# A change to a kernel

A Trainium2 kernel in Tile for eight cores. Each change is traced through the code before it is run; then its result is given, and at the end why.

## The inputs

From the reference program:

~~~python
D_MODEL = 1024
BATCH = 1
SEQ = 2048
DEPTH = 2
HEAD_DIM = 64
MIX_WIDTH = D_MODEL
A_HEADS = MIX_WIDTH // 2 // HEAD_DIM
A_PATTERNS = ((128, 1), (512, 4), (2048, 16))
B_HEADS = MIX_WIDTH // 2 // (2 * HEAD_DIM)
C_HEADS = MIX_WIDTH // HEAD_DIM
C_KV_HEADS = C_HEADS // 4
C_HALF_WINDOW = 128
Q_BLOCK = 128
A_WIDTH = A_HEADS * HEAD_DIM
B_QK_WIDTH = B_HEADS * 2 * HEAD_DIM
B_V_WIDTH = B_HEADS * 2 * HEAD_DIM
EVEN_IN = 3 * A_WIDTH + 2 * B_QK_WIDTH + B_V_WIDTH + MIX_WIDTH
C_KV_WIDTH = C_KV_HEADS * HEAD_DIM
ODD_IN = MIX_WIDTH + 2 * C_KV_WIDTH + MIX_WIDTH
EPS = 1e-6
NEG_INF = -1e30
kernel_name = "hybrid_dilated_diff_swa_encoder"
_drawn_inputs = setup_float32
def setup_float32(seed: int = 0) -> dict:
    key = jax.random.key(0)
    ks = jax.random.split(key, 16)
    n_even = (DEPTH + 1) // 2
    n_odd = DEPTH // 2
    def nrm(k, shape, scale):
        return jax.random.normal(k, shape, jnp.float32) * scale
    return {
        "x": nrm(ks[0], (BATCH, SEQ, D_MODEL), 1.0),
        "c": nrm(ks[1], (BATCH, D_MODEL), 1.0),
        "ada_w": nrm(ks[2], (DEPTH, D_MODEL, 3 * D_MODEL), 0.5 * D_MODEL ** -0.5),
        "ada_b": nrm(ks[3], (DEPTH, 3 * D_MODEL), 0.02),
        "norm_g": 1.0 + nrm(ks[4], (DEPTH, D_MODEL), 0.05),
        "ab_w_in": nrm(ks[5], (n_even, D_MODEL, EVEN_IN), D_MODEL ** -0.5),
        "ab_w_out": nrm(ks[6], (n_even, MIX_WIDTH, D_MODEL), MIX_WIDTH ** -0.5),
        "diff_lq1": nrm(ks[7], (n_even, HEAD_DIM), 0.1),
        "diff_lk1": nrm(ks[8], (n_even, HEAD_DIM), 0.1),
        "diff_lq2": nrm(ks[9], (n_even, HEAD_DIM), 0.1),
        "diff_lk2": nrm(ks[10], (n_even, HEAD_DIM), 0.1),
        "diff_subln_g": 1.0 + nrm(ks[11], (n_even, 2 * HEAD_DIM), 0.05),
        "c_w_in": nrm(ks[12], (n_odd, D_MODEL, ODD_IN), D_MODEL ** -0.5),
        "c_w_out": nrm(ks[13], (n_odd, MIX_WIDTH, D_MODEL), MIX_WIDTH ** -0.5),
        "c_sink": nrm(ks[14], (n_odd, C_HEADS), 1.0),
        "final_g": 1.0 + nrm(ks[15], (D_MODEL,), 0.05),
    }
def setup_float32(seed=0):
    import zlib
    import numpy as np
    out = dict(_drawn_inputs(seed))
    spreads = {}
    factors = {'ada_b': 4.138,
     'norm_g': 5.104,
     'diff_lq1': 64.0,
     'diff_lk1': 64.0,
     'diff_lq2': 8.0,
     'diff_lk2': 8.0,
     'diff_subln_g': 8.0,
     'c_sink': 7.19}
    for name, (base, spread) in spreads.items():
        noise = np.random.default_rng([zlib.crc32(name.encode()), seed]).standard_normal(out[name].shape)
        drawn = base * np.exp(spread * noise) if base else spread * noise
        out[name] = __import__('jax').numpy.asarray(drawn.astype(out[name].dtype))
    for name, factor in factors.items():
        out[name] = (out[name] * factor).astype(out[name].dtype)
    return out
def setup_inputs():
    return {k: jnp.asarray(v).astype(jnp.bfloat16) for k, v in setup_float32(0).items()}
~~~

## The kernel

This version passes the check below.

~~~python
import numpy as np
import concourse.bass as bass
from concourse import mybir
from concourse.kernels.custom_comms.mesh import (
    tile_mesh_allgather_device,
    tile_mesh_alltoall_device,
)
GROUPS = [list(range(8))]
F32 = mybir.dt.float32
F16 = mybir.dt.float16
BF16 = mybir.dt.bfloat16
I32 = mybir.dt.int32
AF = mybir.ActivationFunctionType
ALU = mybir.AluOpType
AX = mybir.AxisListType
EPS = 1e-6
BIG = 1e30
def input_shard_spec():
    core = ("core_a", "core_b", "hbm")
    return {"ada_w": (None, None, core), "ada_b": (None, core)}
def core_table():
    t = np.zeros((8, 128, 8), np.float32)
    for p in range(8):
        sa = 2.0 ** -(p + 1)
        sb = 2.0 ** (-2.0 * (p // 2 + 1))
        t[p, :, 0] = sa
        t[p, :, 1] = sb
        t[p, :64, 2] = 0.125 / sa
        t[p, 64:, 2] = 0.125
        t[p, :, 3] = BIG if p == 0 else 0.0
        t[p, :, 4] = BIG if p == 7 else 0.0
    return t.reshape(8 * 128, 8)
C_SLOPES = [float(2.0 ** (-(h + 1) / 2.0)) for h in range(16)]
def c_table():
    t = np.zeros((128, 8), np.float32)
    for c in range(8):
        gp, r = c // 4, c % 4
        t[:64, c] = 0.125 / C_SLOPES[8 * gp + r]
        t[64:, c] = 0.125 / C_SLOPES[8 * gp + 4 + r]
    return t
def dist_b_table():
    p = np.arange(128)[:, None]
    j = np.arange(4096)[None, :]
    return np.abs(2048 + p - j).astype(np.float16)
def aug_table():
    pos = np.arange(2048, dtype=np.float32)
    t = np.zeros((8, 4, 3, 2048), np.float32)
    for p in range(8):
        sb = 2.0 ** (-2.0 * (p // 2 + 1))
        t[p, 2, 0] = pos * sb
        t[p, 3, 0] = 1.0
        for v, sgn in ((1, 1.0), (2, -1.0)):
            t[p, 0, v] = 1.0
            t[p, 1, v] = 1.0
            t[p, 2, v] = -sgn
            t[p, 3, v] = sgn * sb * pos
    return t.reshape(32, 3 * 2048).astype(np.float16)
BAND_COLS = {}
def band_table():
    p = np.arange(128)[:, None]
    cols = []
    at = 0
    def add(key, n, base, half, mult, lo=0, hi=None):
        nonlocal at
        j = np.arange(n)[None, :]
        d = np.abs(p + base - j).astype(np.float32)
        d = np.where(d <= half, d * mult, BIG).astype(np.float32)
        d[:, :lo] = BIG
        if hi is not None:
            d[:, hi:] = BIG
        cols.append(d)
        BAND_COLS[key] = (at, n)
        at += n
    for pi, mult in ((0, 1), (1, 4)):
        add((pi, "m"), 256, 64, 64, mult)
        add((pi, "f"), 256, 64, 64, mult, lo=64)
        add((pi, "l"), 256, 64, 64, mult, hi=192)
    add((2, "m"), 128, 0, 64, 16)
    add(("C", 0), 384, 128, 128, 1)
    add(("C", 1), 384, 128, 128, 1)
    return np.concatenate(cols, axis=1)
def kernel(tc, ins, outs):
    nc = tc.nc
    out = outs[0]
    pid = nc.partition_id()
    ctab_d = nc.inline_tensor(core_table(), name="core_tab")
    qtab_d = nc.inline_tensor(c_table(), name="q_tab")
    id_d = nc.inline_tensor(np.eye(128, dtype=np.float32), name="id_tab")
    import ml_dtypes
    distb_d = nc.inline_tensor(dist_b_table(), name="distb_tab")
    aug_d = nc.inline_tensor(aug_table(), name="aug_tab")
    corr_np = np.maximum(np.arange(128)[:, None] - np.arange(128)[None, :], 0).astype(np.float16)
    corr_d = nc.inline_tensor(corr_np, name="corr_tab")
    bands_np = band_table().astype(ml_dtypes.bfloat16)
    bands_d = nc.inline_tensor(bands_np, name="bands_tab")
    vd = nc.dram_tensor("va_lin", [2048 + 512, 64], F16)
    od = nc.dram_tensor("oa_lin", [2048, 3, 66], F32)
    from contextlib import ExitStack
    es = ExitStack()
    const = es.enter_context(tc.tile_pool(name="const", bufs=1))
    wpool = es.enter_context(tc.tile_pool(name="wpool", bufs=1))
    big = es.enter_context(tc.tile_pool(name="big", bufs=1))
    work = es.enter_context(tc.tile_pool(name="work", bufs=2))
    ps = ExitStack()
    def psum_pools(nS, nT, nO):
        mk = lambda name, n: ps.enter_context(tc.tile_pool(name=name, bufs=n, space=bass.MemoryType.PSUM))
        return mk("psS", nS), mk("psT", nT), mk("psO", nO)
    psS, psT, psO = psum_pools(2, 2, 2)
    flip = [0]
    def evac(out_ap, in_ap):
        flip[0] ^= 1
        if flip[0]:
            nc.vector.tensor_copy(out_ap, in_ap)
        else:
            nc.scalar.copy(out_ap, in_ap)
    xown = const.tile([128, 2, 1024], BF16, name="xown")
    nc.sync.dma_start(xown[:], ins["x"][0, bass.ds(pid * 256, 256), :].rearrange("(t p) d -> p t d", p=128))
    cT = const.tile([128, 8], BF16, name="cT")
    nc.scalar.dma_start(cT[:], ins["c"][0, :].rearrange("(k p) -> p k", p=128))
    idf = const.tile([128, 128], F32, name="idf")
    nc.scalar.dma_start(idf[:], id_d[:, :])
    ada0 = big.tile([128, 8, 384], BF16, name="ada0", tag="t5")
    nc.sync.dma_start(ada0[:], ins["ada_w"][0].rearrange("(k p) n -> p k n", p=128))
    adab = const.tile([128, 2, 3], BF16, name="adab")
    for l in range(2):
        nc.scalar.dma_start(adab[:, l, :], ins["ada_b"][l].rearrange("(j p) -> p j", p=128))
    ctab = const.tile([128, 8], F32, name="ctab")
    nc.sync.dma_start(ctab[:], ctab_d[bass.ds(pid * 128, 128), :])
    qtab = const.tile([128, 8], F32, name="qtab")
    nc.scalar.dma_start(qtab[:], qtab_d[:, :])
    ng = const.tile([128, 2, 8], BF16, name="ng")
    for l in range(2):
        nc.scalar.dma_start(ng[:, l, :], ins["norm_g"][l].rearrange("(k p) -> p k", p=128))
    id16 = const.tile([128, 128], F16, name="id16")
    nc.vector.tensor_copy(id16[:], idf[:])
    idb = const.tile([128, 128], BF16, name="idb")
    nc.vector.tensor_copy(idb[:], idf[:])
    ones16 = const.tile([128, 128], F16, name="ones16")
    nc.vector.memset(ones16[:], 1.0)
    mhalf = const.tile([128, 16], F32, name="mhalf")
    nc.gpsimd.memset(mhalf[:], -0.5)
    w0 = ins["ab_w_in"][0].rearrange("(k p) n -> p k n", p=128)
    wr = big.tile([128, 8, 448], BF16, name="wr", tag="wr")
    WR = ((0, (pid * 64, 64)), (64, (pid * 64 + 1536, 64)), (128, (pid * 64 + 512, 64)), (192, (pid * 64 + 2048, 64)), (256, (pid * 64 + 1024, 64)), (320, ((pid // 2) * 128 + 2560, 128)))
    def load_wr(i):
        o, (c0, n) = WR[i]
        nc.sync.dma_start(wr[:, :, o:o + n], w0[:, :, bass.ds(c0, n)])
    for i in range(3):
        load_wr(i)
    cth = const.tile([128, 8], F32, name="cth")
    nc.scalar.activation(cth[:], cT[:], AF.Tanh, scale=0.5)
    nc.vector.tensor_scalar(cth[:], cth[:], 1.0, 0.5, ALU.add, ALU.mult)
    nc.vector.tensor_tensor(cth[:], cth[:], cT[:], ALU.mult)
    cs = const.tile([128, 8, 2], F16, name="cs")
    nc.vector.tensor_copy(cs[:, :, 0], cth[:])
    nc.vector.tensor_tensor(cs[:, :, 1], cth[:], cs[:, :, 0], ALU.subtract)
    modA = const.tile([128, 2, 8], F32, name="modA")
    gate = [const.tile([128, 1024], F16, name=f"gate{l}") for l in range(2)]
    def mod_send(l, ada):
        mrow = const.tile([128, 3], F32, name=f"mrow{l}")
        mps = psO.tile([128, 512], F32, name="o")
        for j in range(3):
            for k in range(8):
                nc.tensor.matmul(mps[:, 2 * j:2 * j + 2], lhsT=ada[:, k, j * 128:(j + 1) * 128], rhs=cs[:, k, :], start=(k == 0), stop=(k == 7))
        mv = mps[:, 0:6].rearrange("p (j e) -> p j e", e=2)
        nc.vector.tensor_tensor(mrow[:], mv[:, :, 0], adab[:, l, :], ALU.add)
        nc.vector.tensor_tensor(mrow[:], mrow[:], mv[:, :, 1], ALU.add)
        mall = const.tile([128, 24], F32, name=f"mall{l}")
        tile_mesh_allgather_device(tc, mall[:].rearrange("p (r j) -> p r j", r=8), mrow[:], "R p f -> S p R f", replica_groups=GROUPS)
        return mrow, mall
    def mod_use(l, mall):
        nc.vector.scalar_tensor_tensor(modA[:, l, :], mall[:, 8:16], 1.0, ng[:, l, :], ALU.add, ALU.mult)
    def gate_use(l, mall):
        gps = psS.tile([128, 1024], F32, name="S")
        for hh in range(2):
            dgg = work.tile([128, 4, 128], F16, name="dgg", tag="SbA")
            nc.gpsimd.tensor_tensor(dgg[:], id16[:].unsqueeze(1).to_broadcast([128, 4, 128]), mall[:, 16 + hh * 4:20 + hh * 4].unsqueeze(2).to_broadcast([128, 4, 128]), ALU.mult)
            nc.tensor.matmul(gps[:, hh * 512:(hh + 1) * 512], lhsT=ones16[:], rhs=dgg[:].rearrange("p a b -> p (a b)"), start=True, stop=True)
        nc.scalar.copy(gate[l][:], gps[:])
    mrow0, mall0 = mod_send(0, ada0)
    nc.vector.tensor_copy(wr[0:1, 0, 192:193], mrow0[0:1, 0:1])
    for i in range(3, 6):
        load_wr(i)
    def rstd_from(dst, src, n, scale):
        nc.vector.tensor_scalar(dst, src, scale, EPS, ALU.mult, ALU.add)
        nc.gpsimd.tensor_tensor(dst, dst, mhalf[:, 0:n], ALU.pow)
    ss = const.tile([128, 2], F32, name="ss")
    rstd = const.tile([128, 2], F32, name="rstd")
    junk = work.tile([128, 2, 1024], BF16, name="junk", tag="PB", bufs=1)
    nc.scalar.activation(junk[:, 0, :], xown[:, 0, :], AF.Square, accum_out=ss[:, 0:1])
    nc.vector.tensor_tensor_reduce(junk[:, 1, :], xown[:, 1, :], xown[:, 1, :], 1.0, 0.0, ALU.mult, ALU.add, ss[:, 1:2])
    rstd_from(rstd[:], ss[:], 2, 1.0 / 1024)
    rhl = const.tile([128, 2, 2], F16, name="rhl")
    nc.vector.tensor_copy(rhl[:, 0, :], rstd[:])
    nc.vector.tensor_tensor(rhl[:, 1, :], rstd[:], rhl[:, 0, :], ALU.subtract)
    dg2 = work.tile([128, 2, 2, 128], F16, name="dg2", tag="SbA")
    for e in range(2):
        nc.vector.tensor_tensor(dg2[:, e, :, :], id16[:].unsqueeze(1).to_broadcast([128, 2, 128]), rhl[:, e, :].unsqueeze(2).to_broadcast([128, 2, 128]), ALU.mult)
    rp = psO.tile([128, 512], F32, name="o")
    for e in range(2):
        nc.tensor.matmul(rp[:, 0:256], lhsT=ones16[:], rhs=dg2[:, e, :, :].rearrange("p a b -> p (a b)"), start=(e == 0), stop=(e == 1))
    rb = const.tile([128, 256], F32, name="rb")
    nc.scalar.copy(rb[:], rp[:, 0:256])
    hs = const.tile([128, 2, 8, 128], F16, name="hs")
    hA = [big.tile([128, 8, 8, 128], F16, name=f"hA{t}", tag=f"hT{t}") for t in range(2)]
    xh = []
    for tt in range(2):
        tp = psT.tile([128, 1024], BF16, name="T")
        for c in range(8):
            nc.tensor.transpose(tp[:, c * 128:(c + 1) * 128], xown[:, tt, c * 128:(c + 1) * 128], idb[:])
        xh_ = work.tile([128, 8, 128], F32, name="xh", tag="SbA")
        nc.vector.tensor_tensor(xh_[:], tp[:].rearrange("p (c i) -> p c i", c=8), rb[:, tt * 128:(tt + 1) * 128].unsqueeze(1).to_broadcast([128, 8, 128]), ALU.mult)
        xh.append(xh_)
    mod_use(0, mall0)
    for tt in range(2):
        for c in range(8):
            if c % 2 == 0:
                nc.vector.tensor_scalar(hs[:, tt, c, :], xh[tt][:, c, :], modA[:, 0, c:c + 1], mall0[:, c:c + 1], ALU.mult, ALU.add)
            else:
                nc.scalar.activation(hs[:, tt, c, :], xh[tt][:, c, :], AF.Identity, scale=modA[:, 0, c:c + 1], bias=mall0[:, c:c + 1])
        tile_mesh_allgather_device(tc, hA[tt][:].rearrange("p r c i -> p r (c i)"), hs[:, tt, :, :].rearrange("p c i -> p (c i)"), "R p f -> S p R f", replica_groups=GROUPS)
    qT = big.tile([128, 2048], F16, name="qT", tag="t7")
    kT = big.tile([128, 256 + 2048 + 256], F16, name="kT", tag="t5")
    nc.gpsimd.memset(kT[:, 0:256], 0.0)
    nc.gpsimd.memset(kT[:, 2304:2560], 0.0)
    vsb = big.tile([128, 16, 193], F16, name="vsb", tag="t6")
    nc.gpsimd.memset(vsb[:, :, 192:193], 1.0)
    def b_copy(rg):
        rs = slice(rg * 512, (rg + 1) * 512)
        nc.sync.dma_start(qB[0:64, rs], qT[64:128, rs])
        for v in range(2):
            nc.sync.dma_start(kB[0:64, v, rs], kT[64:128, 256 + rg * 512:256 + (rg + 1) * 512])
    kB = const.tile([68, 2, 2048], F16, name="kB")
    qB = const.tile([68, 2048], F16, name="qB")
    def rows_of(ap, tt, hh):
        return ap.rearrange("p (r t i) -> p t r i", t=2, i=128)[:, tt, 4 * hh:4 * hh + 4, :]
    def proj_stage(tt, hh):
        pq = psS.tile([128, 1024], F32, name="S")
        for m in range(2):
            for k in range(8):
                nc.tensor.matmul(pq[:, m * 512:(m + 1) * 512], lhsT=wr[:, k, m * 128:(m + 1) * 128], rhs=hA[tt][:, 4 * hh:4 * hh + 4, k, :], start=(k == 0), stop=(k == 7))
        v4 = lambda ap: ap.rearrange("p (r i) -> p r i", r=4)
        nc.scalar.activation(rows_of(qT[:], tt, hh), v4(pq[:, 0:512]), AF.Identity, scale=ctab[:, 2:3])
        nc.vector.tensor_copy(rows_of(kT[:, 256:2304], tt, hh), v4(pq[:, 512:1024]))
        for j2 in range(2):
            pv = psO.tile([128, 512], F32, name="o")
            for jj in range(2):
                rr = 4 * hh + j2 * 2 + jj
                for k in range(8):
                    nc.tensor.matmul(pv[:, jj * 192:(jj + 1) * 192], lhsT=hA[tt][:, rr, k, :], rhs=wr[:, k, 256:448], start=(k == 0), stop=(k == 7))
            r0 = 4 * hh + j2 * 2
            evac(vsb[:].rearrange("p (r t) d -> p t r d", t=2)[:, tt, r0:r0 + 2, 0:192], pv[:, 0:384].rearrange("p (r d) -> p r d", r=2))
    def after_gather(tile_ap):
        nc.vector.tensor_copy(tile_ap, hA[1][0:1, 0, 0, 0:1])
    ada1 = big.tile([128, 8, 384], BF16, name="ada1", tag="t8")
    after_gather(ada1[0:1, 0, 0:1])
    nc.sync.dma_start(ada1[:], ins["ada_w"][1].rearrange("(k p) n -> p k n", p=128))
    augr = aug_d[bass.ds(pid * 4, 4), :]
    nc.sync.dma_start(qB[64:68, :], augr[:, 0:2048])
    nc.sync.dma_start(kB[64:68, :, :], augr[:, 2048:6144].rearrange("a (v n) -> a v n", v=2))
    proj_stage(0, 0)
    proj_stage(0, 1)
    gate_use(0, mall0)
    proj_stage(1, 0)
    mrow1, mall1 = mod_send(1, ada1)
    b_copy(0)
    b_copy(1)
    proj_stage(1, 1)
    b_copy(2)
    b_copy(3)
    mod_use(1, mall1)
    gate_use(1, mall1)
    distB = const.tile([128, 4096], F16, name="distB")
    after_gather(distB[0:1, 0:1])
    nc.sync.dma_start(distB[:], distb_d[:, :])
    nc.vector.tensor_scalar(distB[:], distB[:], ctab[:, 1:2], None, ALU.mult)
    corr = const.tile([128, 128], F16, name="corr")
    nc.sync.dma_start(corr[:], corr_d[:, :])
    nc.vector.tensor_scalar(corr[:], corr[:], ctab[:, 1:2], -2.0, ALU.mult, ALU.mult)
    bands = const.tile([128, bands_np.shape[1]], BF16, name="bands")
    after_gather(bands[0:1, 0:1])
    nc.sync.dma_start(bands[:], bands_d[:, :])
    def bandap(key):
        at, n = BAND_COLS[key]
        return bands[:, at:at + n]
    dA = {k: bandap(k) for k in BAND_COLS if k[0] != "C"}
    dC = [bandap(("C", j)) for j in range(2)]
    nc.vector.tensor_scalar(dC[0][:, 0:128], dC[0][:, 0:128], ctab[:, 3:4], None, ALU.add)
    nc.vector.tensor_scalar(dC[1][:, 256:384], dC[1][:, 256:384], ctab[:, 4:5], None, ALU.add)
    zt = const.tile([128, 128], F16, name="zt")
    nc.gpsimd.memset(zt[:], 0.0)
    vdA = vd[:, :]
    nc.sync.dma_start(vdA[0:256, :].rearrange("(p a) d -> p (a d)", p=128), zt[:])
    nc.sync.dma_start(vdA[2304:2560, :].rearrange("(p a) d -> p (a d)", p=128), zt[:])
    nc.sync.dma_start(vdA[256:2304, :].rearrange("(t p) d -> p t d", p=128), vsb[:, :, 0:64])
    vas = big.tile([128, 53, 64], F16, name="vas", tag="wr")
    va1 = vas[:, 0:17, :]
    va2 = vas[:, 17:37, :].rearrange("p (r t) d -> p r t d", r=4)
    va3 = vas[:, 37:53, :]
    nc.sync.dma_start(va1, vdA[256 - 64:256 - 64 + 17 * 128, :].rearrange("(t p) d -> p t d", p=128))
    for r in range(4):
        nc.sync.dma_start(va2[:, r, :, :], vdA[0:2560, :].rearrange("(t p r) d -> p r t d", p=128, r=4)[:, r, :, :])
    nc.sync.dma_start(va3, vdA[256:2304, :].rearrange("(p r) d -> p r d", r=16))
    wg0 = wpool.tile([128, 8, 1024], BF16, name="wg0", tag="wg0")
    nc.gpsimd.tensor_copy(wg0[0:1, 0, 0:1], qT[0:1, 512:513])
    nc.sync.dma_start(wg0[:], w0[:, :, 3072:4096])
    wo0 = wpool.tile([128, 8, 1024], BF16, name="wo0", tag="wo")
    nc.gpsimd.tensor_copy(wo0[0:1, 0, 0:1], qT[0:1, 512:513])
    nc.sync.dma_start(wo0[:], ins["ab_w_out"][0].rearrange("(k p) n -> p k n", p=128))
    w1 = ins["c_w_in"][0].rearrange("(k p) n -> p k n", p=128)
    wq1 = big.tile([128, 8, 1024], BF16, name="wq1", tag="hT0")
    wg1 = big.tile([128, 8, 1024], BF16, name="wg1", tag="hT1")
    for c in range(8):
        gp, r = c // 4, c % 4
        for e in range(2):
            h = 8 * gp + 4 * e + r
            nc.sync.dma_start(wq1[:, :, c * 128 + e * 64:c * 128 + e * 64 + 64], w1[:, :, h * 64:(h + 1) * 64])
    nc.sync.dma_start(wg1[:], w1[:, :, 1536:2560])
    fg = const.tile([128, 1024], BF16, name="fg")
    nc.sync.dma_start(fg[:], ins["final_g"][:].rearrange("(o n) -> o n", o=1).to_broadcast([128, 1024]))
    sink = const.tile([128, 16], BF16, name="sink")
    nc.sync.dma_start(sink[:], ins["c_sink"][0:1, :].to_broadcast([128, 16]))
    sinkf = const.tile([128, 16], F32, name="sinkf")
    nc.vector.tensor_copy(sinkf[:], sink[:])
    subg = const.tile([128, 1], BF16, name="subg")
    nc.sync.dma_start(subg[:], ins["diff_subln_g"][0, :].rearrange("(p o) -> p o", o=1))
    ysc = const.tile([128, 2], F32, name="ysc")
    nc.vector.memset(ysc[:, 0:1], 0.5)
    nc.vector.tensor_scalar(ysc[:, 1:2], subg[:], 0.5 * 0.8, None, ALU.mult)
    lqk = const.tile([128, 4, 64], BF16, name="lqk")
    for i, nme in enumerate(("diff_lq1", "diff_lk1", "diff_lq2", "diff_lk2")):
        nc.sync.dma_start(lqk[:, i, :], ins[nme][0:1, :].to_broadcast([128, 64]))
    lam = const.tile([128, 4], F32, name="lam")
    ljunk = const.tile([128, 64], F32, name="ljunk")
    for i in range(2):
        nc.vector.tensor_tensor_reduce(ljunk[:], lqk[:, 2 * i, :], lqk[:, 2 * i + 1, :], 1.0, 0.0, ALU.mult, ALU.add, lam[:, i:i + 1])
    nc.scalar.activation(lam[:, 0:2], lam[:, 0:2], AF.Exp)
    nc.vector.tensor_tensor(lam[:, 2:3], lam[:, 1:2], lam[:, 0:1], ALU.subtract)
    nc.vector.tensor_scalar(lam[:, 3:4], lam[:, 2:3], -0.2, None, ALU.add)
    oA = [big.tile([128, 16, 66], F32, name=f"oA{p}", tag=("rb", "t4", "t3")[p]) for p in range(3)]
    aS, aP, aT = {}, {}, {}
    def a_scores(pi, grp):
        n = 256 if pi < 2 else 128
        Sp = psS.tile([128, 1024], F32, name="S")
        Sb = work.tile([128, 4, 256], F32, name="SbA")
        aS[pi, grp] = Sb
        for u in range(4):
            t = grp * 4 + u
            if pi == 0:
                q = qT[0:64, t * 128:(t + 1) * 128]
                k = kT[0:64, 256 + t * 128 - 64:256 + t * 128 + 192]
            elif pi == 1:
                r, b = t // 4, t % 4
                q = qT[0:64, :].rearrange("p (i r) -> p r i", r=4)[:, r, b * 128:(b + 1) * 128]
                k = kT[0:64, :].rearrange("p (i r) -> p r i", r=4)[:, r, b * 128:b * 128 + 256]
            else:
                q = qT[0:64, :].rearrange("p (i r) -> p r i", r=16)[:, t, :]
                k = kT[0:64, 256:2304].rearrange("p (i r) -> p r i", r=16)[:, t, :]
            nc.tensor.matmul(Sp[:, u * 256:u * 256 + n], lhsT=q, rhs=k, start=True, stop=True)
        for u in range(4):
            t = grp * 4 + u
            if pi == 0:
                key = "f" if t == 0 else ("l" if t == 15 else "m")
            elif pi == 1:
                key = "f" if t % 4 == 0 else ("l" if t % 4 == 3 else "m")
            else:
                key = "m"
            nc.vector.tensor_tensor_reduce(Sb[:, u, 0:n], Sp[:, u * 256:u * 256 + n], dA[pi, key], ctab[:, 0:1], -BIG * 10, ALU.subtract, ALU.max, oA[pi][:, t, 65:66])
        nm = work.tile([128, 4], F32, name="nmA")
        nc.vector.tensor_scalar(nm[:], oA[pi][:, grp * 4:grp * 4 + 4, 65], -1.0, None, ALU.mult)
        aP[pi, grp] = nm
    def a_exp(pi, grp):
        n = 256 if pi < 2 else 128
        Sb, nm = aS[pi, grp], aP[pi, grp]
        P = work.tile([128, 4, 256], F16, name="PA")
        for u in range(4):
            t = grp * 4 + u
            nc.scalar.activation(P[:, u, 0:n], Sb[:, u, 0:n], AF.Exp, bias=nm[:, u:u + 1], accum_out=oA[pi][:, t, 64:65])
        aP[pi, grp] = P
    def a_trans(pi, grp):
        n = 256 if pi < 2 else 128
        nch = n // 128
        P = aP[pi, grp]
        PT = work.tile([128, 1024], F16, name="PTA", tag="PT", bufs=2)
        Tp = psT.tile([128, 1024], F16, name="T")
        for u in range(4):
            for ch in range(nch):
                i = u * nch + ch
                nc.tensor.transpose(Tp[:, i * 128:(i + 1) * 128], P[:, u, ch * 128:(ch + 1) * 128], id16[:])
        nc.vector.tensor_copy(PT[:, 0:4 * n], Tp[:, 0:4 * n])
        aT[pi, grp] = PT
    def a_pv(pi, grp):
        nch = 2 if pi < 2 else 1
        PT = aT[pi, grp]
        op = psT.tile([128, 512], F32, name="T")
        for u in range(4):
            t = grp * 4 + u
            for ch in range(nch):
                i = u * nch + ch
                if pi == 0:
                    v = va1[:, t + ch, :]
                elif pi == 1:
                    v = va2[:, t // 4, t % 4 + ch, :]
                else:
                    v = va3[:, t, :]
                nc.tensor.matmul(op[:, u * 64:(u + 1) * 64], lhsT=PT[:, i * 128:(i + 1) * 128], rhs=v, start=(ch == 0), stop=(ch == nch - 1))
        nc.scalar.copy(oA[pi][:, grp * 4:grp * 4 + 4, 0:64], op[:, 0:256].rearrange("p (a b) -> p a b", a=4))
    sendB = big.tile([128, 8, 2, 128], F16, name="sendB", tag="t8")
    mxB = const.tile([128, 16, 2], F32, name="mxB")
    nmB = const.tile([128, 16], F32, name="nmB")
    mhl = const.tile([128, 2, 2, 66], F16, name="mhl")
    nc.gpsimd.memset(mhl[:], 0.0)
    rlB = const.tile([128, 16], F32, name="rlB")
    def b_max(t, hf):
        Sp = psS.tile([128, 1024], F32, name="S")
        k0 = hf * 1024
        nc.tensor.matmul(Sp[:, 0:512], lhsT=qT[64:128, t * 128:(t + 1) * 128], rhs=kT[64:128, 256 + k0:256 + k0 + 512], start=True, stop=True)
        nc.tensor.matmul(Sp[:, 512:1024], lhsT=qB[0:64, t * 128:(t + 1) * 128], rhs=kB[0:64, 0, k0 + 512:k0 + 1024], start=True, stop=True)
        junk = work.tile([128, 1024], BF16, name="Bj", tag="Bj", bufs=1)
        d0 = 2048 - t * 128 + k0
        nc.vector.tensor_tensor_reduce(junk[:], Sp[:], distB[:, d0:d0 + 1024], 1.0, -BIG * 10 if hf == 0 else mxB[:, t, 0:1], ALU.subtract, ALU.max, mxB[:, t, hf:hf + 1])
    def b_rows(b):
        mh = mhl[:, b % 2, :, :]
        ts = slice(2 * b, 2 * b + 2)
        nc.vector.tensor_scalar(nmB[:, ts], mxB[:, ts, 1], -1.0, None, ALU.mult)
        nc.vector.tensor_copy(mh[:, :, 64], nmB[:, ts])
        nc.vector.tensor_tensor(mh[:, :, 65], nmB[:, ts], mh[:, :, 64], ALU.subtract)
    def b_rows2(b):
        mh = mhl[:, b % 2, :, :]
        mt = psT.tile([128, 512], F32, name="T")
        for e in range(2):
            nc.tensor.matmul(mt[0:66, e * 128:(e + 1) * 128], lhsT=mh[:, e, :], rhs=id16[:], start=True, stop=True)
        nc.vector.tensor_copy(qB[64:66, b * 256:(b + 1) * 256], mt[64:66, 0:256])
    accB, PB = {}, {}
    def b_scores(sl):
        b, g = sl // 4, sl % 4
        Sp = psS.tile([128, 1024], F32, name="S")
        for j in range(4):
            kt = g * 4 + j
            ks = slice(kt * 128, (kt + 1) * 128)
            if kt < 2 * b or kt > 2 * b + 1:
                nc.tensor.matmul(Sp[:, j * 256:(j + 1) * 256], lhsT=kB[:, 0 if kt < 2 * b else 1, ks], rhs=qB[:, b * 256:(b + 1) * 256], start=True, stop=True)
                continue
            for e in range(2):
                o = Sp[:, j * 256 + e * 128:j * 256 + (e + 1) * 128]
                t = 2 * b + e
                qs = qB[:, t * 128:(t + 1) * 128]
                nc.tensor.matmul(o, lhsT=kB[:, 1 if kt > t else 0, ks], rhs=qs, start=True, stop=(kt != t))
                if kt == t:
                    nc.tensor.matmul(o, lhsT=id16[:], rhs=corr[:], start=False, stop=True)
        PB[sl] = Sp
    def b_exp(sl):
        P = work.tile([128, 1024], F16, name="PTB", tag="PTB", bufs=3)
        nc.scalar.activation(P[:], PB[sl][:], AF.Exp)
        PB[sl] = P
    def b_pv(sl):
        b, g = sl // 4, sl % 4
        if g == 0:
            accB[b] = psO.tile([128, 512], F32, name="o")
        acc, P = accB[b], PB[sl]
        for j in range(4):
            kt = g * 4 + j
            for e in range(2):
                nc.tensor.matmul(acc[:, e * 129:(e + 1) * 129], lhsT=P[:, j * 256 + e * 128:j * 256 + (e + 1) * 128], rhs=vsb[:, kt, 64:193], start=(kt == 0 and e == 0), stop=(kt == 15 and e == 1))
        if g == 3:
            av = acc[:, 0:258].rearrange("p (e d) -> p e d", e=2)
            nc.vector.reciprocal(rlB[:, 2 * b:2 * b + 2], av[:, :, 128])
            nc.vector.tensor_tensor(sendB[:, b, :, :], av[:, :, 0:128], rlB[:, 2 * b:2 * b + 2].unsqueeze(2).to_broadcast([128, 2, 128]), ALU.mult)
    def fold_gate0():
        for k in range(8):
            nc.gpsimd.tensor_tensor(wo0g[:, k, :], wo0[:, k, :], gate[0][:], ALU.mult)
    wo0g = wo0[:].bitcast(F16)
    odA = od[:, :, :]
    odv = {1: odA[:, 1, :].rearrange("(b i r) d -> i r b d", i=128, r=4), 2: odA[:, 2, :].rearrange("(i r) d -> i r d", r=16)}
    def od_store(pi, grp):
        src = oA[pi][:, grp * 4:grp * 4 + 4, :]
        if pi == 1:
            nc.sync.dma_start(odv[1][:, grp, :, :], src)
        elif pi == 2:
            nc.sync.dma_start(odv[2][:, grp * 4:grp * 4 + 4, :], src)
    om = big.tile([128, 2, 16, 66], F32, name="om", tag="om")
    def od_load(pi):
        nc.sync.dma_start(om[:, pi - 1, :, :], odA[:, pi, :].rearrange("(t i) d -> i t d", i=128))
    def merge_a():
        sendA = big.tile([128, 8, 2, 64], F16, name="sendA", tag="t3")
        o3 = [oA[0][:, :, :], om[:, 0, :, :], om[:, 1, :, :]]
        M = const.tile([128, 16], F32, name="mergeM")
        nc.vector.tensor_tensor(M[:], o3[0][:, :, 65], o3[1][:, :, 65], ALU.max)
        nc.vector.tensor_tensor(M[:], M[:], o3[2][:, :, 65], ALU.max)
        wts = const.tile([128, 3, 16], F32, name="wts")
        for p in range(3):
            nc.vector.tensor_tensor(wts[:, p, :], o3[p][:, :, 65], M[:], ALU.subtract)
        nc.scalar.activation(wts[:], wts[:], AF.Exp)
        den = const.tile([128, 2, 16], F32, name="den")
        nc.vector.tensor_tensor(den[:, 0, :], wts[:, 0, :], o3[0][:, :, 64], ALU.mult)
        for p in (1, 2):
            nc.vector.tensor_tensor(den[:, 1, :], wts[:, p, :], o3[p][:, :, 64], ALU.mult)
            nc.vector.tensor_tensor(den[:, 0, :], den[:, 0, :], den[:, 1, :], ALU.add)
        nc.vector.reciprocal(den[:, 1, :], den[:, 0, :])
        nc.vector.tensor_tensor(wts[:], wts[:], den[:, 1, :].unsqueeze(1).to_broadcast([128, 3, 16]), ALU.mult)
        for p in range(3):
            (nc.vector if p == 0 else nc.gpsimd).tensor_tensor(o3[p][:, :, 0:64], o3[p][:, :, 0:64], wts[:, p, :].unsqueeze(2).to_broadcast([128, 16, 64]), ALU.mult)
        nc.vector.tensor_tensor(o3[0][:, :, 0:64], o3[0][:, :, 0:64], o3[1][:, :, 0:64], ALU.add)
        nc.vector.tensor_tensor(sendA[:].rearrange("p s t d -> p (s t) d"), o3[0][:, :, 0:64], o3[2][:, :, 0:64], ALU.add)
        recvA = big.tile([128, 8, 2, 64], F16, name="recvA", tag="wr")
        tile_mesh_alltoall_device(tc, recvA[:].rearrange("p r t d -> p r (t d)"), sendA[:].rearrange("p r t d -> p r (t d)"), replica_groups=GROUPS)
        return recvA
    ps.close()
    psS, psT, psO = psum_pools(3, 1, 1)
    agroups = [(pi, grp) for pi in (1, 2, 0) for grp in range(4)]
    LA = [2 * n - 3 for n in range(12)]
    a_scores(*agroups[0])
    for i in range(4):
        b_max(i // 2, i % 2)
    b_rows(0)
    a_exp(*agroups[0])
    a_scores(*agroups[1])
    b_max(2, 0)
    a_trans(*agroups[0])
    b_rows2(0)
    b_max(2, 1)
    b_scores(0)
    for sl in range(32):
        b_exp(sl)
        if sl + 6 < 32:
            b_max((sl + 6) // 2, (sl + 6) % 2)
        if sl % 4 == 2 and sl < 30:
            b_rows2(sl // 4 + 1)
        if sl + 1 < 32:
            b_scores(sl + 1)
        for n, L in enumerate(LA):
            if sl == L + 3:
                a_pv(*agroups[n])
                od_store(*agroups[n])
                if n in (3, 7):
                    od_load(agroups[n][0])
        for n, L in enumerate(LA):
            if sl == L + 2:
                a_trans(*agroups[n])
            if sl == L:
                a_scores(*agroups[n])
        b_pv(sl)
        for n, L in enumerate(LA):
            if sl == L + 1:
                a_exp(*agroups[n])
        if sl % 4 == 1 and sl < 29:
            b_rows(sl // 4 + 1)
        if sl == 8:
            fold_gate0()
        if sl == 24:
            recvA = merge_a()
    ps.close()
    psS, psT, psO = psum_pools(2, 2, 2)
    recvB = big.tile([128, 8, 2, 128], F16, name="recvB", tag="t3")
    tile_mesh_alltoall_device(tc, recvB[:].rearrange("p r t d -> p r (t d)"), sendB[:].rearrange("p r t d -> p r (t d)"), replica_groups=GROUPS)
    def gate_proj(wg, hsrc, name, tag):
        sg = big.tile([128, 8, 256], F16, name=name, tag=tag)
        for c2 in range(4):
            gp = psO.tile([128, 512], F32, name="o")
            for cc in range(2):
                c = c2 * 2 + cc
                for k in range(8):
                    nc.tensor.matmul(gp[:, cc * 256:(cc + 1) * 256], lhsT=wg[:, k, c * 128:(c + 1) * 128], rhs=hsrc(k), start=(k == 0), stop=(k == 7))
            th = work.tile([128, 512], F32, name="th", tag="PT", bufs=2)
            nc.scalar.activation(th[:], gp[:], AF.Tanh, scale=0.5)
            nc.vector.scalar_tensor_tensor(sg[:, c2 * 2:c2 * 2 + 2, :].rearrange("p a b -> p (a b)"), th[:], 1.0, gp[:], ALU.add, ALU.mult)
        return sg
    def mix_tile(tt, yrows, sg, scales, wo, xres, xnew):
        yT = big.tile([128, 8, 128], F16, name="yT", tag=f"yT{tt}")
        for c4 in range(2):
            Tp = psT.tile([128, 1024], F16, name="T")
            for cc in range(4):
                nc.tensor.transpose(Tp[:, cc * 128:(cc + 1) * 128], yrows(tt, c4 * 4 + cc), id16[:])
            nc.vector.scalar_tensor_tensor(yT[:, c4 * 4:c4 * 4 + 4, :], Tp[:, 0:512].rearrange("p (a b) -> p a b", a=4), scales[c4], sg[:, c4 * 4:c4 * 4 + 4, tt * 128:(tt + 1) * 128], ALU.mult, ALU.mult)
        po = psS.tile([128, 1024], F32, name="S")
        for n in range(2):
            for c in range(8):
                nc.tensor.matmul(po[:, n * 512:(n + 1) * 512], lhsT=yT[:, c, :], rhs=wo[:, c, n * 512:(n + 1) * 512], start=(c == 0), stop=(c == 7))
            ns = slice(n * 512, (n + 1) * 512)
            nc.vector.tensor_tensor(xnew[:, tt, ns], po[:, ns], xres[:, tt, ns], ALU.add)
    def row_rstd(tt, x, ss, r):
        junk1 = work.tile([128, 1024], F16, name="sqj", tag="PA")
        for n in range(2):
            ns = slice(n * 512, (n + 1) * 512)
            nc.scalar.activation(junk1[:, ns], x[:, tt, ns], AF.Square, accum_out=ss[:, tt, n:n + 1])
        nc.vector.tensor_tensor(r[:, tt:tt + 1], ss[:, tt, 0:1], ss[:, tt, 1:2], ALU.add)
        rstd_from(r[:, tt:tt + 1], r[:, tt:tt + 1], 1, 1.0 / 1024)
    wkv1 = big.tile([128, 8, 512], BF16, name="wkv1", tag="rb")
    nc.sync.dma_start(wkv1[:], w1[:, :, 1024:1536])
    sg0 = gate_proj(wg0, lambda k: hs[:, :, k, :], "sg0", "t4")
    yB = work.tile([128, 2, 4, 128], F16, name="yB", tag="PA")
    df = work.tile([128, 2, 4, 128], F32, name="df", tag="SbA")
    ssB = const.tile([128, 2, 4], F32, name="ssB")
    rB = const.tile([128, 2, 4], F32, name="rB")
    junkB = work.tile([128, 128], F32, name="junkB")
    for tt in range(2):
        rv = recvB[:, :, tt, :].rearrange("p (h j) d -> p h j d", j=2)
        nc.vector.scalar_tensor_tensor(df[:, tt, :, :], rv[:, :, 1, :], lam[:, 3:4], rv[:, :, 0, :], ALU.mult, ALU.add)
        for h in range(4):
            nc.scalar.activation(junkB[:], df[:, tt, h, :], AF.Square, accum_out=ssB[:, tt, h:h + 1])
    rstd_from(rB[:].rearrange("p a b -> p (a b)"), ssB[:].rearrange("p a b -> p (a b)"), 8, 1.0 / 128)
    nc.vector.tensor_tensor(yB[:].rearrange("p a b d -> p (a b) d"), df[:].rearrange("p a b d -> p (a b) d"), rB[:].rearrange("p a b -> p (a b)").unsqueeze(2).to_broadcast([128, 8, 128]), ALU.mult)
    yA = work.tile([128, 2, 512], F16, name="yA", tag="PA")
    for tt in range(2):
        nc.gpsimd.tensor_copy(yA[:, tt, :].rearrange("p (r d) -> p r d", r=8), recvA[:, :, tt, :])
    def yrows0(tt, c):
        if c < 4:
            return yA[:, tt, c * 128:(c + 1) * 128]
        return yB[:, tt, c - 4, :]
    x1 = big.tile([128, 2, 1024], F32, name="x1", tag="om")
    wo1 = wpool.tile([128, 8, 1024], BF16, name="wo1", tag="wo")
    ss1 = const.tile([128, 2, 2], F32, name="ss1")
    r1 = const.tile([128, 2], F32, name="r1")
    h1T = big.tile([128, 8, 256], F16, name="h1T", tag="t7")
    kvs = big.tile([128, 2, 512], F16, name="kvs", tag="wr")
    kvall = wpool.tile([128, 10, 2, 512], F16, name="kvall", tag="wg0")
    nc.gpsimd.memset(kvall[:, 0, :, :], 0.0)
    nc.gpsimd.memset(kvall[:, 9, :, :], 0.0)
    q1T = big.tile([128, 8, 256], F16, name="q1T", tag="t4")
    def ln1(tt):
        row_rstd(tt, x1, ss1, r1)
        xn = work.tile([128, 1024], F16, name="xn", tag="SbA")
        nc.vector.tensor_scalar(xn[:], x1[:, tt, :], r1[:, tt:tt + 1], None, ALU.mult)
        tp = psT.tile([128, 1024], F16, name="T")
        for c in range(8):
            nc.tensor.transpose(tp[:, c * 128:(c + 1) * 128], xn[:, c * 128:(c + 1) * 128], id16[:])
        for c in range(8):
            dst = h1T[:, c, tt * 128:(tt + 1) * 128]
            if c % 2 == 0:
                nc.vector.tensor_scalar(dst, tp[:, c * 128:(c + 1) * 128], modA[:, 1, c:c + 1], mall1[:, c:c + 1], ALU.mult, ALU.add)
            else:
                nc.scalar.activation(dst, tp[:, c * 128:(c + 1) * 128], AF.Identity, scale=modA[:, 1, c:c + 1], bias=mall1[:, c:c + 1])
    def kv_proj(tt):
        ts = slice(tt * 128, (tt + 1) * 128)
        pk = psO.tile([128, 512], F32, name="o")
        for m in range(2):
            for k in range(8):
                nc.tensor.matmul(pk[:, m * 128:(m + 1) * 128], lhsT=wkv1[:, k, m * 128:(m + 1) * 128], rhs=h1T[:, k, ts], start=(k == 0), stop=(k == 7))
        for k in range(8):
            nc.tensor.matmul(pk[:, 256:512], lhsT=h1T[:, k, ts], rhs=wkv1[:, k, 256:512], start=(k == 0), stop=(k == 7))
        evac(kvs[:, tt, :], pk[:])
    def q_proj(tt):
        ts = slice(tt * 128, (tt + 1) * 128)
        for c4 in range(2):
            pq = psO.tile([128, 512], F32, name="o")
            for cc in range(4):
                c = c4 * 4 + cc
                for k in range(8):
                    nc.tensor.matmul(pq[:, cc * 128:(cc + 1) * 128], lhsT=wq1[:, k, c * 128:(c + 1) * 128], rhs=h1T[:, k, ts], start=(k == 0), stop=(k == 7))
            nc.vector.tensor_tensor(q1T[:, c4 * 4:c4 * 4 + 4, ts], pq[:].rearrange("p (a b) -> p a b", a=4), qtab[:, c4 * 4:c4 * 4 + 4].unsqueeze(2).to_broadcast([128, 4, 128]), ALU.mult)
    ysc0 = [ysc[:, 0:1], ysc[:, 1:2]]
    mix_tile(0, yrows0, sg0, ysc0, wo0g, xown, x1)
    mix_tile(1, yrows0, sg0, ysc0, wo0g, xown, x1)
    ln1(0)
    nc.sync.dma_start(wo1[:], ins["c_w_out"][0].rearrange("(k p) n -> p k n", p=128))
    wo1g = wo1[:].bitcast(F16)
    for k in range(8):
        nc.gpsimd.tensor_tensor(wo1g[:, k, :], wo1[:, k, :], gate[1][:], ALU.mult)
    kv_proj(0)
    q_proj(0)
    ln1(1)
    kv_proj(1)
    tile_mesh_allgather_device(tc, kvall[:, 1:9, :, :].rearrange("p r t f -> p r (t f)"), kvs[:].rearrange("p t f -> p (t f)"), "R p f -> S p R f", replica_groups=GROUPS)
    q_proj(1)
    sg1 = gate_proj(wg1, lambda k: h1T[:, k, :], "sg1", "wm")
    win = big.tile([128, 4, 512], F16, name="win", tag="t8")
    nc.vector.tensor_copy(win[:], kvall[:].rearrange("p s t f -> p (s t) f")[:, bass.ds(pid * 2 + 1, 4), :])
    yC = big.tile([128, 2, 1024], F16, name="yC", tag="t3")
    Mx = const.tile([128, 2, 16], F32, name="Mx")
    nMx = const.tile([128, 2, 16], F32, name="nMx")
    lC = const.tile([128, 2, 16], F32, name="lC")
    def attn_c(tt, half):
        if True:
            op = psO.tile([128, 512], F32, name="o")
            for pr in range(4):
                heads = [half * 8 + pr, half * 8 + 4 + pr]
                c = half * 4 + pr
                Sp = psS.tile([128, 1024], F32, name="S")
                Sb = work.tile([128, 2, 384], F32, name="SbA")
                P = work.tile([128, 2, 384], F16, name="PA")
                for e, h in enumerate(heads):
                    nc.tensor.matmul(Sp[:, e * 512:e * 512 + 384], lhsT=q1T[e * 64:(e + 1) * 64, c, tt * 128:(tt + 1) * 128], rhs=win[e * 64:(e + 1) * 64, tt:tt + 3, half * 128:(half + 1) * 128], start=True, stop=True)
                for e, h in enumerate(heads):
                    nc.vector.tensor_tensor_reduce(Sb[:, e, :], Sp[:, e * 512:e * 512 + 384], dC[tt], C_SLOPES[h], sinkf[:, h:h + 1], ALU.subtract, ALU.max, Mx[:, tt, h:h + 1])
                    nc.vector.tensor_scalar(nMx[:, tt, h:h + 1], Mx[:, tt, h:h + 1], -1.0, None, ALU.mult)
                    nc.scalar.activation(P[:, e, :], Sb[:, e, :], AF.Exp, bias=nMx[:, tt, h:h + 1], accum_out=lC[:, tt, h:h + 1])
                Tp = psT.tile([128, 1024], F16, name="T")
                PT = work.tile([128, 1024], F16, name="PTA", tag="PT", bufs=2)
                for e in range(2):
                    for ch in range(3):
                        i = e * 3 + ch
                        nc.tensor.transpose(Tp[:, i * 128:(i + 1) * 128], P[:, e, ch * 128:(ch + 1) * 128], id16[:])
                evac(PT[:, 0:768], Tp[:, 0:768])
                for e, h in enumerate(heads):
                    g = h // 4
                    for ch in range(3):
                        i = e * 3 + ch
                        nc.tensor.matmul(op[:, (h % 8) * 64:(h % 8) * 64 + 64], lhsT=PT[:, i * 128:(i + 1) * 128], rhs=win[:, tt + ch, 256 + g * 64:256 + (g + 1) * 64], start=(ch == 0), stop=(ch == 2))
            hs = slice(half * 8, half * 8 + 8)
            es_ = work.tile([128, 8], F32, name="esk")
            nc.vector.tensor_tensor(es_[:], sinkf[:, hs], Mx[:, tt, hs], ALU.subtract)
            nc.scalar.activation(es_[:], es_[:], AF.Exp)
            nc.vector.tensor_tensor(es_[:], es_[:], lC[:, tt, hs], ALU.add)
            nc.vector.reciprocal(es_[:], es_[:])
            nc.vector.tensor_tensor(yC[:, tt, half * 512:(half + 1) * 512].rearrange("p (h d) -> p h d", h=8), op[:].rearrange("p (h d) -> p h d", h=8), es_[:].unsqueeze(2).to_broadcast([128, 8, 64]), ALU.mult)
    def yrows1(tt, c):
        return yC[:, tt, c * 128:(c + 1) * 128]
    ss2 = const.tile([128, 2, 2], F32, name="ss2")
    r2 = const.tile([128, 2], F32, name="r2")
    ysc1 = [ysc[:, 0:1], ysc[:, 0:1]]
    fin = big.tile([128, 2, 1024], BF16, name="fin", tag="t5")
    def finish_tile(tt):
        mix_tile(tt, yrows1, sg1, ysc1, wo1g, x1, x1)
        row_rstd(tt, x1, ss2, r2)
        for n in range(2):
            ns = slice(n * 512, (n + 1) * 512)
            nc.vector.scalar_tensor_tensor(fin[:, tt, ns], x1[:, tt, ns], r2[:, tt:tt + 1], fg[:, ns], ALU.mult, ALU.mult)
        fall = (big if tt == 0 else wpool).tile([128, 8, 1024], BF16, name="fall", tag="hT0" if tt == 0 else "wg0")
        tile_mesh_allgather_device(tc, fall[:], fin[:, tt, :], "R p f -> S p R f", replica_groups=GROUPS)
        dst = out[0, :, :].rearrange("(r t p) d -> t p r d", t=2, p=128)
        for r in range(2):
            nc.sync.dma_start(dst[tt, :, r * 4:r * 4 + 4, :], fall[:, r * 4:r * 4 + 4, :])
    attn_c(0, 0)
    attn_c(0, 1)
    attn_c(1, 0)
    finish_tile(0)
    attn_c(1, 1)
    finish_tile(1)
    ps.close()
    es.close()
~~~

## The check

Each version is built for the chip and then run in the instruction-level simulator with its race detector on. The run must end, and the outputs must be finite and agree with the reference within bounds. A version can fail by a data race, a semaphore race, a deadlock, NaN or inf, wrong values, a read of memory that it has not written, or a refusal by the build. The simulator fills memory that was never written with NaN and refuses most reads of bytes that still belong to an earlier tile. Tile gives a tile its slot at its first write; tiles of one tag take their slots in the order in which the code first writes them, while other ready work may be reordered; a deadlock over slots is found when the kernel is built.

## Change 1, to the kernel above

~~~diff
--- before.py
+++ after.py
@@ -218,7 +218,12 @@
                 nc.vector.tensor_scalar(hs[:, tt, c, :], xh[tt][:, c, :], modA[:, 0, c:c + 1], mall0[:, c:c + 1], ALU.mult, ALU.add)
             else:
                 nc.scalar.activation(hs[:, tt, c, :], xh[tt][:, c, :], AF.Identity, scale=modA[:, 0, c:c + 1], bias=mall0[:, c:c + 1])
-        tile_mesh_allgather_device(tc, hA[tt][:].rearrange("p r c i -> p r (c i)"), hs[:, tt, :, :].rearrange("p c i -> p (c i)"), "R p f -> S p R f", replica_groups=GROUPS)
+    hv = [hA[tt][:].rearrange("p r c i -> p r (c i)") for tt in range(2)]
+    with tc.collective(replica_groups=GROUPS, shared_outs=hv, sems=2) as cc:
+        for tt in range(2):
+            cc.remote_dma_broadcast_einops(hv[tt], hs[:, tt, :, :].rearrange("p c i -> p (c i)"), remote_sem=cc.sems[tt], repeat="R p f -> S p R f")
+        for tt in range(2):
+            cc.wait_inc(cc.sems[tt], 16, acquire=[hv[tt]])
     qT = big.tile([128, 2048], F16, name="qT", tag="t7")
     kT = big.tile([128, 256 + 2048 + 256], F16, name="kT", tag="t5")
     nc.gpsimd.memset(kT[:, 0:256], 0.0)
@@ -251,7 +256,7 @@
             r0 = 4 * hh + j2 * 2
             evac(vsb[:].rearrange("p (r t) d -> p t r d", t=2)[:, tt, r0:r0 + 2, 0:192], pv[:, 0:384].rearrange("p (r d) -> p r d", r=2))
     def after_gather(tile_ap):
-        nc.vector.tensor_copy(tile_ap, hA[1][0:1, 0, 0, 0:1])
+        nc.vector.tensor_copy(tile_ap, hA[1][0:1, 0, 0, 0:tile_ap.shape[-1]])
     ada1 = big.tile([128, 8, 384], BF16, name="ada1", tag="t8")
     after_gather(ada1[0:1, 0, 0:1])
     nc.sync.dma_start(ada1[:], ins["ada_w"][1].rearrange("(k p) n -> p k n", p=128))
@@ -275,6 +280,7 @@
     nc.sync.dma_start(distB[:], distb_d[:, :])
     nc.vector.tensor_scalar(distB[:], distB[:], ctab[:, 1:2], None, ALU.mult)
     corr = const.tile([128, 128], F16, name="corr")
+    after_gather(corr[0:1, 0:1])
     nc.sync.dma_start(corr[:], corr_d[:, :])
     nc.vector.tensor_scalar(corr[:], corr[:], ctab[:, 1:2], -2.0, ALU.mult, ALU.mult)
     bands = const.tile([128, bands_np.shape[1]], BF16, name="bands")
@@ -305,8 +311,6 @@
     nc.gpsimd.tensor_copy(wg0[0:1, 0, 0:1], qT[0:1, 512:513])
     nc.sync.dma_start(wg0[:], w0[:, :, 3072:4096])
     wo0 = wpool.tile([128, 8, 1024], BF16, name="wo0", tag="wo")
-    nc.gpsimd.tensor_copy(wo0[0:1, 0, 0:1], qT[0:1, 512:513])
-    nc.sync.dma_start(wo0[:], ins["ab_w_out"][0].rearrange("(k p) n -> p k n", p=128))
     w1 = ins["c_w_in"][0].rearrange("(k p) n -> p k n", p=128)
     wq1 = big.tile([128, 8, 1024], BF16, name="wq1", tag="hT0")
     wg1 = big.tile([128, 8, 1024], BF16, name="wg1", tag="hT1")
@@ -317,17 +321,21 @@
             nc.sync.dma_start(wq1[:, :, c * 128 + e * 64:c * 128 + e * 64 + 64], w1[:, :, h * 64:(h + 1) * 64])
     nc.sync.dma_start(wg1[:], w1[:, :, 1536:2560])
     fg = const.tile([128, 1024], BF16, name="fg")
+    after_gather(fg[0:1, 0:1])
     nc.sync.dma_start(fg[:], ins["final_g"][:].rearrange("(o n) -> o n", o=1).to_broadcast([128, 1024]))
     sink = const.tile([128, 16], BF16, name="sink")
+    after_gather(sink[0:1, 0:1])
     nc.sync.dma_start(sink[:], ins["c_sink"][0:1, :].to_broadcast([128, 16]))
     sinkf = const.tile([128, 16], F32, name="sinkf")
     nc.vector.tensor_copy(sinkf[:], sink[:])
     subg = const.tile([128, 1], BF16, name="subg")
+    after_gather(subg[0:1, 0:1])
     nc.sync.dma_start(subg[:], ins["diff_subln_g"][0, :].rearrange("(p o) -> p o", o=1))
     ysc = const.tile([128, 2], F32, name="ysc")
     nc.vector.memset(ysc[:, 0:1], 0.5)
     nc.vector.tensor_scalar(ysc[:, 1:2], subg[:], 0.5 * 0.8, None, ALU.mult)
     lqk = const.tile([128, 4, 64], BF16, name="lqk")
+    after_gather(lqk[0:1, :, 0])
     for i, nme in enumerate(("diff_lq1", "diff_lk1", "diff_lq2", "diff_lk2")):
         nc.sync.dma_start(lqk[:, i, :], ins[nme][0:1, :].to_broadcast([128, 64]))
     lam = const.tile([128, 4], F32, name="lam")
@@ -545,6 +553,9 @@
                 a_exp(*agroups[n])
         if sl % 4 == 1 and sl < 29:
             b_rows(sl // 4 + 1)
+        if sl == 4:
+            nc.vector.tensor_copy(wo0[0:1, 0, 0:1], mxB[0:1, 6, 0:1])
+            nc.sync.dma_start(wo0[:], ins["ab_w_out"][0].rearrange("(k p) n -> p k n", p=128))
         if sl == 8:
             fold_gate0()
         if sl == 24:
~~~

### Trace

1. The diff, hunk by hunk.
   - Hunk 1: two `tile_mesh_allgather_device` calls, one per `tt`, become one `tc.collective` with `shared_outs=hv`, two semaphores, two broadcasts from `hs` into `hA[0]` and `hA[1]` (tags `hT0`, `hT1`), and two `wait_inc(..., 16, acquire=[hv[tt]])`.
   - Hunk 2: `after_gather` reads `hA[1][0:1, 0, 0, 0:tile_ap.shape[-1]]` instead of one element.
   - Hunk 3: `after_gather(corr[0:1, 0:1])` before the load of `corr`.
   - Hunk 4: the marker copy and load of `wo0` (tag `wo`) leave the setup part.
   - Hunk 5: `after_gather` on `fg`, `sink`, `subg` and on `lqk[0:1, :, 0]`.
   - Hunk 6: at `sl == 4`, a VectorE copy of `mxB[0:1, 6, 0:1]` into `wo0[0:1, 0, 0:1]`, then the load of `wo0`.

2. Hunk 1, shapes. `hv[tt]` is [128, 8, 1024] F16. The source `hs[:, tt, :, :]` flattened is [128, 1024], and `"R p f -> S p R f"` is the pattern of the removed calls. The loop that writes `hs` finishes both `tt` before the first broadcast. Could `hs` be rewritten while a send is in flight? It lives in `const`, and its only later use is the read `lambda k: hs[:, :, k, :]`, so no write can meet the sends.

3. Hunk 1, semaphores. Each broadcast has its own `cc.sems[tt]`, so increments of gather 0 cannot satisfy the wait for gather 1. The Trainium skill says DMA semaphores step by 16, and that two DMAs in flight on one semaphore can satisfy a wait early. Here eight senders arrive on one semaphore per `tt`. Whether 16 is the full total depends on how `remote_dma_broadcast_einops` and `wait_inc` count, and those lines are left out. `acquire=[hv[tt]]` ties the later reads of each half to its wait. The printed lines show no fault, and none is assumed.

4. Hunk 2, operand widths. For `ada1[0:1, 0, 0:1]`, `distB[0:1, 0:1]` and `bands[0:1, 0:1]` the last dimension is 1, so the old read is unchanged. For `lqk[0:1, :, 0]` the integer index drops the last axis, leaving [1, 4], and the source becomes `hA[1][0:1, 0, 0, 0:4]`, also [1, 4]. The destination steps 64 elements along one partition, a legal free step. Both are in SBUF, so the VectorE copy from F16 to BF16 is allowed. Shapes agree.

5. Hunks 3 and 5, are the marker values replaced before use? `corr`, `fg`, `sink` and `subg` are each fully loaded next. The four `lqk` markers sit at element 0 of rows 0 to 3, and the four loads write `lqk[:, i, :]` for i = 0..3. The write-after-write on each tile orders the load after the marker. No marker survives.

6. Hunk 5, the slot of `hA[1]`. `wg1` has tag `hT1` in `big` with one buffer, and its load is written before the new reads of `hA[1]` for `fg`, `sink`, `subg` and `lqk`. Can this be a slot cycle? `wg1` cannot take the slot until `hA[1]` is released, and the release depends on all accessors, so it now also waits for these four copies. Each copy needs only the finished gather and a `const` tile of its own tag. None needs `wg1` or anything computed from it. The load of `wg1` is held while the ready VectorE copies are scheduled, so the wait has an end. The same relation stops `wg1` from overwriting `hA[1]` under a copy.

7. Hunk 4, what the removed lines guarded. `wo0` is alone in tag `wo` until `wo1`, which is first written after `mix_tile`. `wo0g = wo0[:].bitcast(F16)` is formed before the loop and is only a view. Its first use is `fold_gate0()` at `sl == 8`, after the load at `sl == 4`, so the fold reads loaded weights. The old marker read `qT[0:1, 512:513]`, which `proj_stage` had written.

8. Hunk 6, legality. The copy reads F32 SBUF and writes one BF16 SBUF element, both on partition 0. This is legal. Its purpose is to delay the load until a given maximum exists, so the question is who writes `mxB[0, 6, 0]` before the read.

9. The only writer of `mxB` is `b_max(t, hf)`, through `mxB[:, t, hf:hf + 1]`. No memset of `mxB` is present, although `mhl` beside it has one. The calls, by hand:
   - Before the loop, `for i in range(4): b_max(i // 2, i % 2)` gives (0,0), (0,1), (1,0), (1,1). Then come `b_max(2, 0)` and `b_max(2, 1)`.
   - In the loop, `b_max((sl + 6) // 2, (sl + 6) % 2)`: sl 0 gives (3,0), sl 1 gives (3,1), sl 2 gives (4,0), sl 3 gives (4,1), sl 4 gives (5,0).
   - Then sl 5 gives (5,1), and sl 6 gives (6,0). The last, sl 25, gives (15,1).
   
   At the end of trip 4, the written columns are t = 0..4 in both halves and t = 5 in half 0. Column (6, 0) is first written at trip 6.

10. Could another order rescue the read? The scheduler may move ready work, but dependencies follow the order of the code. The read at `sl == 4` comes before the write at `sl == 6`, so the pair is a write-after-read: `b_max(6, 0)` must wait for this copy. On every schedule the copy precedes the write.

11. Could the bytes hold something valid? `mxB` is a tile of `const` with one buffer and its own tag, so no earlier tile of its tag supplies them. The tile already has its slot from `b_max(0, 0)`, so the build need not stop over a missing slot, but elements (6, 0) hold the fill of never-written memory, NaN. The load of `wo0` would erase the copied value, so the outputs would not show it. The read itself is still one of memory that was never written, which the check names as a failure.

12. Other checks on hunk 6. `mxB[:, t, 0:1]` is used as a seed only at half 1, after its own half 0, so `b_max` stays consistent. The marker and load of `wo0` are ordered by the shared bytes, as is the fold after the load.

13. Weighing. The collective's count in step 3 cannot be decided from the printed lines. Steps 4 to 7 show no fault. Step 9 is certain on every schedule: `mxB[0:1, 6, 0:1]` is read two trips before `b_max(6, 0)` writes it. The forecast is a failure by a read of never-written memory, at the new copy at `sl == 4`; a report of the NaN it carries is the less likely label.

Verdict before the run: it reads memory that it has not written, or goes out of bounds (chance of passing: 5 in 100).

### Result

The version read memory that it had not written, or went out of bounds.

~~~text
concourse.bass_interp.WorkerFailure: Worker process crashed during simulation: 1 (exit code 1), 2 (exit code 1), 3 (exit code 1), 4 (exit code 1), 5 (exit code 1), 6 (exit code 1), 7 (exit code 1), 8 (exit code 1)
Worker 1 raised RuntimeError: Attempt to read data for sbuf tensor mxB_644 (id: 70) accessed memory that's uninitialized
(The other workers' errors are in this exception's `raised`, and on stderr.)
~~~

## Trying a fix

Steps 9 to 11 found it: mxB_644 in worker 1's line is mxB, and the uninitialized element is the [0, 6, 0] copied at sl == 4. The marker needs the newest maximum already written there, [0, 5, 0] of b_max(5, 0), which still delays the load of wo0.

~~~diff
--- before.py
+++ after.py
@@ -555,5 +555,5 @@
             b_rows(sl // 4 + 1)
         if sl == 4:
-            nc.vector.tensor_copy(wo0[0:1, 0, 0:1], mxB[0:1, 6, 0:1])
+            nc.vector.tensor_copy(wo0[0:1, 0, 0:1], mxB[0:1, 5, 0:1])
             nc.sync.dma_start(wo0[:], ins["ab_w_out"][0].rearrange("(k p) n -> p k n", p=128))
         if sl == 8:
~~~

b_max(5, 0) stands earlier in trip 4 than the marker, so the copy waits for a written value, and the load replaces it before fold_gate0 at sl == 8. No tile or slot is added. The stop may have hidden a fault of the two-semaphore gather, but each semaphore gains 8 times 2 = 16, as its wait asks. A pass is likely. Chance of passing: 90 in 100.

The patched version passed the check.

The run confirms that `mxB[0:1, 6, 0:1]` was the fault and that no second one hid behind it; the patched version was not run on a chip. The patch cures the fault and keeps every hunk, none of them tested alone. It gives up tying the load to the maximum of trip 6. By the code, the original read would also be defined at `sl == 6`, still ahead of `fold_gate0()`.

## Why change 1 failed

The deciding rule is the check's own: a VectorE copy that reads SBUF that was never written fails, even where a later load erases the copied value. Before the change the marker of `wo0` read `qT[0:1, 512:513]`, which `proj_stage` had already written in the setup part, so the marker had a producer ahead of it in code order.

On a chip only the checker objects, by the code: the copied value is overwritten by the following load of `wo0[:]` before `fold_gate0()` reads it, so no result depends on it; the marker merely loses its intended delay. Not run on a chip.

The trace in hindsight. Steps 9 and 10 decided it and hold: the count of the `b_max` calls up to the marker, and the exclusion of a rescue by reordering. Step 3 left the count of 16 open because it rested on left-out lines. It is now settled by the tools' source: here, into the SBUF tiles `hA[tt]`, the repeat broadcast adds 2 per sender, 8 × 2 = 16 in all, matching `wait_inc(cc.sems[tt], 16, ...)`; the wait declares a count that holds later accesses of `hv[tt]`. The patched version keeps that collective and every added `after_gather`, and it passes.

To carry over. When a marker copy inside a software-pipelined loop borrows an element to time a load, run the producer's index formula up to that trip and check that the element is already written there, even if the copied value is later overwritten.
